# A change to a kernel

A Trainium2 kernel in Tile. Each change is traced through the code before it is run; then its result is given, and at the end why.

## The reference

~~~python
import numpy as np
def setup_inputs():
    batch, seq, dim = 16, 1024, 512
    return {
        "x": np.random.randn(batch, seq, dim).astype(np.float32),
    }
def reference(x: np.ndarray) -> np.ndarray:
    temp = 0.5
    x_scaled = x / temp
    x_max = np.max(x_scaled, axis=-1, keepdims=True)
    exp_x = np.exp(x_scaled - x_max)
    return (exp_x / np.sum(exp_x, axis=-1, keepdims=True)).astype(np.float32)
import numpy as _np_drawn
_drawn = setup_inputs
def setup_inputs():
    _np_drawn.random.seed(32153532)
    return _drawn()
~~~

## The kernel

This version passes the check below.

~~~python
from contextlib import ExitStack
import concourse.bass as bass
import concourse.tile as tile
from concourse import bass_utils, mybir
from concourse._compat import with_exitstack
@with_exitstack
def kernel_body(
    ctx: ExitStack,
    tc: tile.TileContext,
    x: bass.AP,
    out: bass.AP,
):
    nc = tc.nc
    fp32 = mybir.dt.float32
    P = nc.NUM_PARTITIONS
    AX = mybir.AxisListType.X
    EXP = mybir.ActivationFunctionType.Exp
    COPY = mybir.ActivationFunctionType.Copy
    MAX = mybir.AluOpType.max
    D = x.shape[-1]
    xf = x.flatten_outer_dims()
    of = out.flatten_outer_dims()
    N = xf.shape[0]
    G = 16
    C = N // (P * G)
    assert C * P * G == N
    BUFS = 6
    xr = xf.rearrange("(c p g) d -> c p g d", p=P, g=G)
    outr = of.rearrange("(c p g) d -> c p g d", p=P, g=G)
    WHOLE = [(0, G)]
    LOADS = [[(0, 4), (4, G)]] + [WHOLE] * (C - 1)
    BLOCKS = [[(0, 4), (4, 8), (8, G)]] + [WHOLE] * (C - 2) + [[(0, 8), (8, G)]]
    blocks = [(c, lo, hi) for c in range(C) for lo, hi in BLOCKS[c]]
    n = len(blocks)
    pool = ctx.enter_context(tc.tile_pool(name="data", bufs=1))
    data = pool.tile([P, BUFS, G, D], fp32, name="xt")
    negmax = pool.tile([P, C, G], fp32, name="negmax")
    bias = pool.tile([P, C, G], fp32, name="bias")
    sums = pool.tile([P, C, G], fp32, name="sums")
    recip = pool.tile([P, C, G], fp32, name="recip")
    warm = pool.tile([P, 1], fp32, name="warm")
    ctx.enter_context(tc.tile_critical(no_gpsimd_drain=True))
    vector_done = tc.alloc_semaphore("vector_done")
    scalar_done = tc.alloc_semaphore("scalar_done")
    loaded = {
        (c, hi): tc.alloc_semaphore(f"loaded_{c}_{hi}")
        for c in range(C)
        for _, hi in LOADS[c]
    }
    stored = [tc.alloc_semaphore(f"stored_{c}") for c in range(C)]
    sync_program, vector_program, scalar_program = [], [], []
    counts = {"vector": 0, "scalar": 0}
    def sync(emit):
        sync_program.append(emit)
    def vector(emit, counted=True):
        vector_program.append((emit, counted))
        counts["vector"] += counted
        return counts["vector"]
    def scalar(emit, times=1):
        scalar_program.append((emit, times))
        counts["scalar"] += times
        return counts["scalar"]
    def rows(c, lo, hi):
        return data[:, c % BUFS, lo:hi, :]
    def load(c, lo, hi):
        nc.sync.dma_start(out=rows(c, lo, hi), in_=xr[c][:, lo:hi, :]).then_inc(
            loaded[c, hi], 16
        )
    for c in range(C):
        if c >= BUFS:
            sync(lambda c=c: nc.sync.wait_ge(stored[c - BUFS], 16))
        for lo, hi in LOADS[c]:
            sync(lambda c=c, lo=lo, hi=hi: load(c, lo, hi))
    for c in range(C - BUFS, C):
        sync(lambda c=c: nc.sync.wait_ge(stored[c], 16))
    warmed = vector(lambda: nc.vector.memset(warm, 0.0))
    scalar(lambda: nc.scalar.wait_ge(vector_done, warmed), 0)
    scalar(lambda: nc.scalar.activation(out=warm, in_=warm, func=EXP))
    shifted, summed, inverted, scaled = {}, {}, {}, {}
    arrived = set()
    def shift(i):
        c, lo, hi = blocks[i]
        end = min(e for k, e in loaded if k == c and e >= hi)
        if (c, end) not in arrived:
            vector(lambda: nc.vector.wait_ge(loaded[c, end], 16), False)
            arrived.add((c, end))
        done = vector(
            lambda: nc.vector.tensor_reduce(
                negmax[:, c, lo:hi], rows(c, lo, hi), axis=AX, op=MAX, negate=True
            )
        )
        vector(lambda: nc.vector.wait_ge(vector_done, done), False)
        shifted[i] = vector(
            lambda: nc.vector.tensor_scalar_mul(
                bias[:, c, lo:hi], negmax[:, c, lo:hi], 2.0
            )
        )
    def exponential(c, g):
        row = data[:, c % BUFS, g, :]
        return nc.scalar.activation(
            out=row,
            in_=row,
            func=EXP,
            bias=bias[:, c, g],
            scale=2.0,
            accum_out=sums[:, c, g],
        )
    def exponential_loop(c, lo, hi):
        with nc.scalar.Fori(lo, hi) as g:
            exponential(c, bass.ds(g, 1)).then_inc(scalar_done, 1)
    def exponentials(i):
        c, lo, hi = blocks[i]
        need = shifted[i]
        scalar(lambda: nc.scalar.wait_ge(vector_done, need), 0)
        summed[i] = scalar(lambda: exponential_loop(c, lo, hi), hi - lo)
    def scale_vector(i):
        c, lo, hi = blocks[i]
        k = hi - lo - (hi - lo) // 8
        vector(lambda: nc.vector.wait_ge(scalar_done, summed[i]), False)
        done = inverted[i] = vector(
            lambda: nc.vector.reciprocal(recip[:, c, lo:hi], sums[:, c, lo:hi])
        )
        vector(lambda: nc.vector.wait_ge(vector_done, done), False)
        part = rows(c, lo, lo + k)
        factor = recip[:, c, lo : lo + k].unsqueeze(2).broadcast_to((P, k, D))
        scaled[i] = vector(lambda: nc.vector.tensor_mul(part, part, factor))
    def scale_scalar(i):
        c, lo, hi = blocks[i]
        for g in range(hi - (hi - lo) // 8, hi):
            row = data[:, c % BUFS, g, :]
            if g == hi - (hi - lo) // 8:
                scalar(lambda: nc.scalar.wait_ge(vector_done, inverted[i]), 0)
            scalar(
                lambda row=row, g=g: nc.scalar.activation(
                    out=row, in_=row, func=COPY, scale=recip[:, c, g : g + 1]
                )
            )
    def store(i):
        c, lo, hi = blocks[i]
        if hi < G:
            return
        need = counts["scalar"]
        scalar(lambda: nc.scalar.wait_ge(vector_done, scaled[i]), 0)
        scalar(lambda: nc.scalar.wait_ge(scalar_done, need), 0)
        scalar(
            lambda: nc.scalar.dma_start(out=outr[c], in_=rows(c, 0, G)).then_inc(
                stored[c], 16
            ),
            0,
        )
    shift(0)
    shift(1)
    exponentials(0)
    for i in range(n):
        if i + 1 < n:
            exponentials(i + 1)
        scale_vector(i)
        scale_scalar(i)
        if i + 2 < n:
            shift(i + 2)
        store(i)
    for emit in sync_program:
        emit()
    for emit, counted in vector_program:
        instruction = emit()
        if counted:
            instruction.then_inc(vector_done, 1)
    for emit, times in scalar_program:
        instruction = emit()
        if times == 1:
            instruction.then_inc(scalar_done, 1)
_INS = ['x']
_OUTS = [((16, 1024, 512), 'float32')]
def kernel(**inputs):
    import numpy as _np
    import concourse.bacc as _bacc
    import concourse.tile as _tile
    from concourse import mybir as _mybir
    from concourse.bass_utils import run_bass_kernel_spmd as _run
    nc = _bacc.Bacc("TRN2", target_bir_lowering=False, num_devices=1)
    arrays, args = {}, []
    for name in _INS:
        a = _np.ascontiguousarray(inputs[name])
        if a.dtype.kind in "iu":
            a = a.astype(_np.int64)
        arrays[f"in_{name}_dram"] = a
        args.append(nc.dram_tensor(f"in_{name}_dram", a.shape, _mybir.dt.from_np(a.dtype), kind="ExternalInput").ap())
    for i, (shape, dtype) in enumerate(_OUTS):
        dt = _mybir.dt.from_np(_np.dtype(dtype))
        args.append(nc.dram_tensor(f"out_{i}_dram", shape, dt, kind="ExternalOutput").ap())
    with _tile.TileContext(nc) as tc:
        kernel_body(tc, *args)
    r = _run(nc, [arrays], core_ids=[0])
    got = tuple(r.results[0][f"out_{i}_dram"] for i in range(len(_OUTS)))
    return got[0]
~~~

## The check

Each version is built for the chip and then run in the instruction-level simulator with its race detector on. The run must end, and the outputs must be finite and agree with the reference within bounds. A version can fail by a data race, a semaphore race, a deadlock, NaN or inf, wrong values, a read of memory that it has not written, or a refusal by the build. The simulator fills memory that was never written with NaN and refuses most reads of bytes that still belong to an earlier tile. Tile gives a tile its slot at its first write; tiles of one tag take their slots in the order in which the code first writes them, while other ready work may be reordered; a deadlock over slots is found when the kernel is built.

## Change 1, to the kernel above

~~~diff
--- before.py
+++ after.py
@@ -16,6 +16,7 @@
     AX = mybir.AxisListType.X
     EXP = mybir.ActivationFunctionType.Exp
     COPY = mybir.ActivationFunctionType.Copy
+    ET = mybir.EngineType
     MAX = mybir.AluOpType.max
     D = x.shape[-1]
     xf = x.flatten_outer_dims()
@@ -32,14 +33,17 @@
     BLOCKS = [[(0, 4), (4, 8), (8, G)]] + [WHOLE] * (C - 2) + [[(0, 8), (8, G)]]
     blocks = [(c, lo, hi) for c in range(C) for lo, hi in BLOCKS[c]]
     n = len(blocks)
+    arena = nc.alloc_sbuf_tensor("arena", [P, BUFS, G, D], fp32)
+    print(arena.manual_sbuf_range, nc.sbuf_base, nc.sbuf_top, nc.sbuf_usable_end)
+    place = nc.sbuf_base - BUFS * G * D * 4
+    data = nc.alloc_sbuf_tensor_at("xt", [P, BUFS, G, D], fp32, offset=place)
+    first = nc.alloc_sbuf_tensor_at("xt", [P, BUFS, G, D], fp32, offset=place)
     pool = ctx.enter_context(tc.tile_pool(name="data", bufs=1))
-    data = pool.tile([P, BUFS, G, D], fp32, name="xt")
     negmax = pool.tile([P, C, G], fp32, name="negmax")
     bias = pool.tile([P, C, G], fp32, name="bias")
     sums = pool.tile([P, C, G], fp32, name="sums")
     recip = pool.tile([P, C, G], fp32, name="recip")
     warm = pool.tile([P, 1], fp32, name="warm")
-    ctx.enter_context(tc.tile_critical(no_gpsimd_drain=True))
     vector_done = tc.alloc_semaphore("vector_done")
     scalar_done = tc.alloc_semaphore("scalar_done")
     loaded = {
@@ -62,17 +66,16 @@
         return counts["scalar"]
     def rows(c, lo, hi):
         return data[:, c % BUFS, lo:hi, :]
+    def load_first(c, lo, hi):
+        return nc.sync.dma_start(out=first[:, c, lo:hi, :], in_=xr[c][:, lo:hi, :]).then_inc(loaded[c, hi], 16)
     def load(c, lo, hi):
-        nc.sync.dma_start(out=rows(c, lo, hi), in_=xr[c][:, lo:hi, :]).then_inc(
+        return nc.sync.dma_start(out=rows(c, lo, hi), in_=xr[c][:, lo:hi, :]).then_inc(
             loaded[c, hi], 16
         )
-    for c in range(C):
-        if c >= BUFS:
-            sync(lambda c=c: nc.sync.wait_ge(stored[c - BUFS], 16))
+    for c in range(BUFS, C):
+        sync(lambda c=c: nc.sync.wait_ge(stored[c - BUFS], 16))
         for lo, hi in LOADS[c]:
             sync(lambda c=c, lo=lo, hi=hi: load(c, lo, hi))
-    for c in range(C - BUFS, C):
-        sync(lambda c=c: nc.sync.wait_ge(stored[c], 16))
     warmed = vector(lambda: nc.vector.memset(warm, 0.0))
     scalar(lambda: nc.scalar.wait_ge(vector_done, warmed), 0)
     scalar(lambda: nc.scalar.activation(out=warm, in_=warm, func=EXP))
@@ -137,7 +140,7 @@
             )
     def store(i):
         c, lo, hi = blocks[i]
-        if hi < G:
+        if hi < G or c == C - 1:
             return
         need = counts["scalar"]
         scalar(lambda: nc.scalar.wait_ge(vector_done, scaled[i]), 0)
@@ -159,16 +162,26 @@
         if i + 2 < n:
             shift(i + 2)
         store(i)
-    for emit in sync_program:
-        emit()
-    for emit, counted in vector_program:
-        instruction = emit()
-        if counted:
-            instruction.then_inc(vector_done, 1)
-    for emit, times in scalar_program:
-        instruction = emit()
-        if times == 1:
-            instruction.then_inc(scalar_done, 1)
+    engines = {ET.SP, ET.Activation, ET.DVE}
+    ctx.enter_context(tc.manual_schedule(engines=engines))
+    first_loads = [load_first(c, lo, hi) for c in range(BUFS) for lo, hi in LOADS[c]]
+    with tc.tile_critical(no_gpsimd_drain=True) as section:
+        for emit in sync_program:
+            emit()
+        for emit, counted in vector_program:
+            instruction = emit()
+            if counted:
+                instruction.then_inc(vector_done, 1)
+        for emit, times in scalar_program:
+            instruction = emit()
+            if times == 1:
+                instruction.then_inc(scalar_done, 1)
+    for instruction in first_loads:
+        tc.no_tile_sem_insts.add(instruction.ins.name)
+    nc.scalar.dma_start(out=outr[C - 1], in_=rows(C - 1, 0, G))
+    with tc.tile_critical(no_gpsimd_drain=True):
+        for c in range(C - BUFS, C - 1):
+            nc.sync.wait_ge(stored[c], 16)
 _INS = ['x']
 _OUTS = [((16, 1024, 512), 'float32')]
 def kernel(**inputs):
~~~

### Trace

1. The diff, in order.
 - An `ET` alias is added.
 - `arena`, a raw SBUF tensor of [128, 6, 16, 512] fp32, is allocated. Two handles, `data` and `first`, are made at one `place`, both with the name "xt". The pool tile "xt" goes.
 - The critical section no longer opens before the semaphores are allocated.
 - `load_first` is added, and `load` now returns its instruction.
 - The sync program keeps only c = 6 and 7. The closing waits on `stored` leave it.
 - `store` now skips c = 7, with its two waits and its DMA.
 - A manual schedule over SP, Activation and DVE is entered. The first loads come before the critical section and are added to `no_tile_sem_insts`.
 - The last store follows the section, and a second section waits on `stored[2..6]`.

2. Shapes and space. 16·1024 = 16384 rows, P·G = 2048, so C = 8. One "xt" takes 6·16·512·4 = 196608 bytes per partition, 192 KiB. `arena` replaces the pool tile of the same size, and both handles take `place = nc.sbuf_base - BUFS * G * D * 4`, so they need no further bytes if the base stands just past `arena`. The four statistics are 8·16·4 = 512 bytes each, as before. Growth is nil.

3. Is `place` really the start of `arena`? That holds if `alloc_sbuf_tensor` moves `sbuf_base` up by exactly 196608. The expression and the print are written for that rule, but the allocator's own lines are not printed. With it, the pool begins above the arena and the statistics do not overlap "xt".

4. Who writes the bytes read through `data`? For c = 0..5, `load_first` writes `first[:, c, lo:hi, :]`, and since c % 6 = c, these are the bytes of `data[:, c % BUFS, lo:hi, :]`. For c = 6 and 7, `load` writes slots 0 and 1 through `data`. Every slot is therefore written before use at the same address. Whether the builder accepts one name twice is not shown.

5. Are the first loads ordered before their readers? The pieces are (0,4) and (0,16) for c = 0, and (c,16) for c = 1..5: seven DMAs, each on its own semaphore. `shift(0)` waits `loaded[0,4] >= 16`. `shift(1)` has hi = 8, so the smallest end is 16 and it waits `loaded[0,16]`. `shift(2)` finds (0,16) arrived. A middle trip, c = 3, waits `loaded[3,16]`. The Trainium skill's page on DMA states that only the full 16 means that the data landed, and each semaphore has one DMA of 16. ScalarE follows through `vector_done >= shifted[i]`. This closes without any semaphore of Tile, so the `no_tile_sem_insts` entry removes nothing that a reader needs.

6. Could a first load wait for something inside the section? It waits on nothing and stands before the section on SP. The section's sync program begins with `wait_ge(stored[0], 16)`, which ACT's store of c = 0 meets; that store needs only blocks 0..3 and the loads already issued. Then come load 6, the wait on `stored[1]`, and load 7. No cycle appears.

7. Slot reuse. Load 6 overwrites slot 0 after `stored[0]` reaches 16. The store read its source after `scaled` of its last block and after all scalar work counted so far. For slot 1, `stored[1]` plays the same part.

8. Counts after the edit to `store`. It adds nothing to `counts`, because its three entries have times 0, so skipping c = 7 moves no threshold. `exponentials` adds hi − lo and increments once per loop trip; `times == 1` is false for 4, 8 and 16, so there is no double increment.

9. Does the last store lose its order? The blocks of c = 7 are (0,8) and (8,16). VectorE multiplies 7 rows of each and ScalarE copies rows 7 and 15. The removed lines were `wait_ge(vector_done, scaled[i])` and `wait_ge(scalar_done, need)`. The new `nc.scalar.dma_start(out=outr[C - 1], in_=rows(C - 1, 0, G))` stands outside any critical section and reads `data`. Queue order on ACT alone would not cover the VectorE products, nor the completion of the last ACTIVATE.

10. What can replace those waits is Tile: the section writes `data` through the same handle, and the later DMA reads it, a read after write across the section's end. Tile generates the semaphores for dependencies that it tracks by access history, and treats the section as one unit. The store goes through `data`, not `first`, so handle-level tracking meets the section's writes. Whether a raw tensor enters that history, and whether the manual schedule keeps generated waits, is not in the printed lines. On the documented behaviour the dependency stands.

11. The reverse question: does Tile see `first` written and `data` read, and wait on a load that has lost its Tile semaphore? With separate handles no such wait need arise; if tracking goes by address or name, the builder must handle the exclusion. The printed lines do not decide it.

12. End of the run. `stored[0]` and `stored[1]` are waited on inside the first section, and `stored[2..6]` in the second; `range(2, 7)` gives exactly those. `stored[7]` is neither incremented nor waited on. The last store has no manual increment, so Tile's own semaphore and the tail drain cover it. In the second section SP waits for ACT stores that do not depend on SP any further, so it ends.

13. Operands. Shapes, dtypes and engines of all compute instructions are unchanged. The DMAs are issued from SP and ACT, copy fp32 to fp32, and span 128 partitions.

14. Weighing. No printed line yields a certain race, a missed count or a cycle. The riskiest new access is the last store's read of slot 1, closed by Tile's dependency on the section's writes to `data`. Next comes the twice-used name "xt", which the builder could refuse. The forecast is a pass, with real doubt over builder behaviour.

Verdict before the run: it passes the check (chance of passing: 57 in 100).

### Result

The version read memory that it had not written, or went out of bounds.

~~~text
RuntimeError: Attempt to read data for sbuf tensor xt_55 (id: 7) accessed memory that's potentially conflicting with
  - xt_56 (line 40, id: 8)
~~~

## Trying a fix

The message refuses a read through `xt_55`, id 7, because its bytes conflict with `xt_56`, id 8, from line 40. Line 40 is `first = ...`; line 39 makes `data`, at the same `place`. `load_first` fills slots 0 to 5 through `first`, while `rows` and `exponential` read them through `data`. The equal addresses of step 4 do not make the handles one tensor. A repair must write and read through one handle, and still issue the loads before the main section without Tile waiting for their data. A small critical section around `load` supplies both: the semaphores in `loaded` keep ordering the data. The `no_tile_sem_insts` loop then has no use, since the passing kernel's loads stood in a section without it.

~~~diff
--- before.py
+++ after.py
@@ -38,5 +38,4 @@
     place = nc.sbuf_base - BUFS * G * D * 4
     data = nc.alloc_sbuf_tensor_at("xt", [P, BUFS, G, D], fp32, offset=place)
-    first = nc.alloc_sbuf_tensor_at("xt", [P, BUFS, G, D], fp32, offset=place)
     pool = ctx.enter_context(tc.tile_pool(name="data", bufs=1))
     negmax = pool.tile([P, C, G], fp32, name="negmax")
@@ -67,6 +66,4 @@
     def rows(c, lo, hi):
         return data[:, c % BUFS, lo:hi, :]
-    def load_first(c, lo, hi):
-        return nc.sync.dma_start(out=first[:, c, lo:hi, :], in_=xr[c][:, lo:hi, :]).then_inc(loaded[c, hi], 16)
     def load(c, lo, hi):
         return nc.sync.dma_start(out=rows(c, lo, hi), in_=xr[c][:, lo:hi, :]).then_inc(
@@ -165,5 +162,8 @@
     engines = {ET.SP, ET.Activation, ET.DVE}
     ctx.enter_context(tc.manual_schedule(engines=engines))
-    first_loads = [load_first(c, lo, hi) for c in range(BUFS) for lo, hi in LOADS[c]]
+    with tc.tile_critical(no_gpsimd_drain=True):
+        for c in range(BUFS):
+            for lo, hi in LOADS[c]:
+                load(c, lo, hi)
     with tc.tile_critical(no_gpsimd_drain=True) as section:
         for emit in sync_program:
@@ -177,6 +177,4 @@
             if times == 1:
                 instruction.then_inc(scalar_done, 1)
-    for instruction in first_loads:
-        tc.no_tile_sem_insts.add(instruction.ins.name)
     nc.scalar.dma_start(out=outr[C - 1], in_=rows(C - 1, 0, G))
     with tc.tile_critical(no_gpsimd_drain=True):
~~~

Every access to the slots now goes through `data`, so the named conflict is gone. Seven loads still raise their own semaphores by 16, and all waits on `loaded` stay, so no count moves and no space is added. The risks are the new boundary between sections and the last store, which the refused read hid: it has no manual wait and relies on Tile's dependency on the section. A pass is more likely than not. Chance of passing: 70 in 100.

The patched version passed the check.

The run confirms that with one handle the refused read is gone, and that the last store runs without a reported race; the patched version was not run on a chip. It removes the second handle and keeps the early loads and the late store. It changes no address and no manual wait, so it satisfies the simulator's ownership check rather than mending a fault that a chip would likely meet. The boundary of the added section is order that the handle alone may not need. Neither that section nor the dropped `no_tile_sem_insts` loop was tested alone, and whether Tile waits there for the loads' data is not shown.

## Why change 1 failed

The deciding rule comes from the message and the stated check: the simulator refuses most reads through one tensor of bytes that belong to another, even at the same address. Before the change, a single pool tile `xt` took every load through `rows`, so write and read shared one tensor.

On this pair a chip would likely see no harm. The address is the same, each load has its own semaphore, and readers wait for 16, which the Trainium skill's DMA page gives as the point where all data has landed.

The trace in hindsight. Step 4 went wrong. It asked who writes the bytes read through `data`, found `first`, and concluded "Every slot is therefore written before use at the same address." It assumed that an equal address suffices, though the stated check already refuses most reads of bytes that still belong to an earlier tile.

Step 11 met the split again but asked only about Tile's waits. Step 14 kept the doubt on "the twice-used name", yet the build accepted the name. It also called the last store's read the riskiest new access; reads through `data` of bytes written through `first` come long before it.

Step 10 said that the dependency stood "on the documented behaviour", having itself noted that tracking of a raw tensor was not shown. The patched version keeps the raw tensor and that store without manual waits, and it passed with the race detector on. The run thus agrees with the step's conclusion, though it does not show by which mechanism the store is ordered.

To carry over. When a change puts two tensor handles at one SBUF offset, check for each read whether the bytes may belong to the other handle, by its writes or by its allocation (the message does not say which); equal addresses and correct semaphore waits do not satisfy the simulator's ownership check. The patched version still allocates `arena`, which lies over the same bytes if step 3's rule holds and is never written, and it passes; an overlapping allocation alone therefore need not be refused.
